# A change to a kernel

A Trainium2 kernel in raw Bass. Each change is traced through the code before it is run; then its result is given, and at the end why.

## The inputs

From the reference program:

~~~python
D_MODEL = 1024
BATCH = 1
SEQ = 256
DEPTH = 1
SSD_EXPAND = 2
D_INNER = SSD_EXPAND * D_MODEL
SSD_HEAD_DIM = 64
SSD_HEADS = D_INNER // SSD_HEAD_DIM
SSD_GROUPS = 8
SSD_STATE = 128
SSD_CONV = 5
SSD_CHUNK = 128
CONV_DIM = D_INNER + 2 * SSD_GROUPS * SSD_STATE
ATTN_HEAD_DIM = 64
ATTN_Q_HEADS = D_MODEL // ATTN_HEAD_DIM
ATTN_KV_HEADS = 4
ATTN_WIDTH = ATTN_Q_HEADS * ATTN_HEAD_DIM
KV_WIDTH = ATTN_KV_HEADS * ATTN_HEAD_DIM
WINDOW = 128
BLOCK = 128
N_BUCKETS = 32
MAX_DISTANCE = 128
D_FF = 4 * D_MODEL
EPS = 1e-6
IN_SPLITS = (D_INNER, CONV_DIM, 2 * SSD_HEADS, ATTN_WIDTH, KV_WIDTH, KV_WIDTH, 2 * D_MODEL)
N_IN = sum(IN_SPLITS)
GRID_W = 64
N_HEADS = 8
HEAD_DIM = 64
ATTN_WIDTH_2 = N_HEADS * HEAD_DIM
CONV_WIDTH = D_MODEL // 2
CONV_K = 3
WIN_ROWS_MAX = 8
WIN_COLS = 16
Q_COL_BLOCK = 16
KEY_COL_SPAN = 32
D_FF_2 = 4 * D_MODEL
NEG_INF = -1e30
PROJ_SPLITS = [ATTN_WIDTH_2, ATTN_WIDTH_2, ATTN_WIDTH_2, CONV_WIDTH, CONV_WIDTH, CONV_WIDTH, D_MODEL]
def setup_inputs(seed=0):
    out = dict(first_inputs(seed))
    for name, value in second_inputs(seed + 1).items():
        if name != "x":
            out[name + "_2"] = value
    return out
def setup_inputs(seed=0):
    import zlib
    import numpy as np
    out = dict(_drawn_inputs(seed))
    spreads = {}
    factors = {'attn_sink': 8.0,
     'norm1_g_2': 4.884,
     'q_norm_g_2': 64.0,
     'k_norm_g_2': 64.0,
     'norm2_g_2': 35.408,
     'rpb_2': 8.0}
    for name, (base, spread) in spreads.items():
        noise = np.random.default_rng([zlib.crc32(name.encode()), seed]).standard_normal(out[name].shape)
        drawn = base * np.exp(spread * noise) if base else spread * noise
        out[name] = __import__('jax').numpy.asarray(drawn.astype(out[name].dtype))
    for name, factor in factors.items():
        out[name] = (out[name] * factor).astype(out[name].dtype)
    return out
~~~

## The kernel

This version passes the check below. Parts that the changes do not touch are left out, as marked.

~~~python
from contextlib import ExitStack
import concourse.bass as bass
# ... lines 3 to 8 stand in the diff
P = 128
TOK = 256
RT = TOK // P
D = 1024
EPS = 1e-6
NEG = -1e30
D_INNER = 2048
HEADS = 32
GROUPS = 8
PER_GROUP = HEADS // GROUPS
GW = D_INNER // GROUPS
# ... lines 20 to 25 left out
HD = 64
# ... lines 27 to 33 left out
GRID_W = 64
# ... lines 35 to 59 left out
S_WO2 = 111
S_MI2 = 115
S_MO2 = 131
SLOTS = 147
# ... lines 64 to 70 stand in the diff
    PARAM_AT[_name] = (sum(w for n, w in PARAMS[:len(PARAM_AT)]), _width)
PARAM_COLS = sum(w for _, w in PARAMS)
STRETCHES = [
    ("q", S_Q, "feat", 4), ("kv", S_KV, "kv", 2), ("dt", S_DT, "dt", 1), ("xbc", S_XBC, "feat", 16),
# ... lines 75 to 94 left out
def build(nc, w_stream, w_dt, x_in, params_in, table_in, onehot_in, gate_bias_in, post_in, rpb_in,
# ... lines 96 to 98 left out
    with ctx:
        base = (nc.sbuf_base + 31) // 32 * 32
        def at(name, shape, offset, dt=F32):
            return nc.alloc_sbuf_tensor_at(name, shape, dt, offset=base + offset)
# ... lines 103 to 106 left out
        def param(name):
            first, width = PARAM_AT[name]
            return params[:, first:first + width]
        ident = param("ident")
        flip = param("flip")
        tri = param("tri").rearrange("p (m k) -> p m k", m=4)
        gain = param("gain").rearrange("p (n k) -> p n k", n=4)
        ssd_gain = param("ssd_gain")
        conv_w = param("conv_w").rearrange("p (t k) -> p t k", t=CONV_TAPS)
        conv_b = param("conv_b")
# ... lines 117 to 122 stand in the diff
            for s in shape[1:]:
                n *= s
            start = (top[0] + 31) // 32 * 32
            top[0] = start + 4 * n
            return at(name, shape, start)
        a_pos = scratch("a_pos", [P, 2 * HEADS])
        neg_sink = scratch("neg_sink", [P, Q_HEADS])
        dt = scratch("dt", [P, RT, 2 * HEADS])
        adt = scratch("adt", [P, RT, 2 * HEADS])
        sums = scratch("sums", [P, 4, HEADS])
# ... lines 133 to 135 left out
        row_scale = scratch("row_scale", [P, 3, 2])
        soft = scratch("soft", [P, 2, 6, 4])
        gstat = scratch("gstat", [P, 3, RT * GROUPS])
# ... lines 139 to 144 stand in the diff
        ot_hi = at("ot_hi", [P, 8, TOK], 100352, F32R)
        ot_lo = at("ot_lo", [P, 8, TOK], 108544, F32R)
        x = at("x", [P, RT, D], 100352)
# ... lines 148 to 152 left out
        xtok = at("xtok", [P, RT, D_INNER], 159584)
# ... lines 154 to 160 left out
        prob_t1 = [at(f"prob_t1_{i}", [P, RT, 4, P], 124928 + 4096 * i) for i in range(2)]
        onehot = at("onehot", [33, REL_W], 133120)
        table = at("table", [33, Q_HEADS], 135168)
# ... lines 164 to 172 stand in the diff
        yt_lo = at("yt_lo", [P, 16, TOK], 133120, F32R)
        ff_hi = at("ff_hi", [P, 32, TOK], 116736, F32R)
        ff_lo = at("ff_lo", [P, 32, TOK], 149504, F32R)
# ... lines 176 to 194 left out
        ps = ctx.enter_context(nc.psum_tensor("ps", [P, 8, 512], F32))
        def sem(name):
            return ctx.enter_context(nc.semaphore(name))
        landed = [sem(f"piece_landed{i}") for i in range(RAW_RING)]
        hi_ready, lo_ready, piece_done = sem("hi_ready"), sem("lo_ready"), sem("piece_done")
        filled = [sem(f"bank_filled{b}") for b in range(8)]
        drained = [sem(f"bank_drained{b}") for b in range(8)]
        act_chain, dve_chain = sem("act_chain"), sem("dve_chain")
        x_landed = [sem(f"x_landed{r}") for r in range(RT)]
        params_landed, rel_landed = sem("params_landed"), sem("rel_landed")
        row_one, rel_saved, bias1_landed = sem("row_one"), sem("rel_saved"), sem("bias1_landed")
        pads_zero, a_ready = sem("pads_zero"), sem("a_ready")
        ssq_ready, meansq_ready, root_ready = sem("ssq_ready"), sem("meansq_ready"), sem("root_ready")
        hn_ready, turned_hi, x_ready = sem("hn_ready"), sem("turned_hi"), sem("x_ready")
        dt_neg, dt_exp, adt_ready, state_scaled = sem("dt_neg"), sem("dt_exp"), sem("adt_ready"), sem("state_scaled")
# ... lines 210 to 220 stand in the diff
        bias2_landed, bias2_masked = sem("bias2_landed"), sem("bias2_masked")
        hsq_copied, hsum_ready, hmean_ready, hroot_ready, qk_normed = (
            sem("hsq_copied"), sem("hsum_ready"), sem("hmean_ready"), sem("hroot_ready"), sem("qk_normed"))
        tap2_ready, conv2_ready, co_hi_ready, co_ready = (
            sem("tap2_ready"), sem("conv2_ready"), sem("co_hi_ready"), sem("co_ready"))
        scale_ready, wide_ready, row_ready = sem("scale_ready"), sem("wide_ready"), sem("row_ready")
        out_saved = sem("out_saved")
        uses, fills, where = [0] * 8, [0] * 8, {}
        def ready(eng, key):
            eng.wait_ge(*where[key][2])
        def emptied(eng, key):
            eng.wait_ge(drained[where[key][0]], where[key][1] + 1)
        def drain_of(key):
            return drained[where[key][0]], 1
# ... lines 235 to 238 left out
        def _(pe):
            def claim(key, b):
                if uses[b]:
                    pe.wait_ge(drained[b], uses[b])
                where[key] = [b, uses[b], None]
                uses[b] += 1
            def fill_of(key):
                b = where[key][0]
                fills[b] += 1
                where[key][2] = (filled[b], fills[b])
                return filled[b], 1
# ... lines 250 to 260 left out
            def stream(s):
                name, form, chunk, part, opens, closes = slots[s]
                hi, lo = w_hi[s % SPLIT_RING], w_lo[s % SPLIT_RING]
                pe.wait_ge(lo_ready, s + 1)
                if form == "acc":
                    a_hi, a_lo = gathered[name]
                    for n in range(2):
                        for r in range(RT):
# ... lines 269 to 277 left out
                            if closes and b < 3:
                                ins.then_inc(*fill_of((name, n, r)))
# ... lines 280 to 296 left out
                for half in range(2):
# ... lines 298 to 321 left out
                    elif closes:
                        ins.then_inc(*fill_of(key))
                if closes:
                    pair[0] ^= 1
            def turn_pairs(name, source, count, first=0):
                for j in range(first, first + count):
# ... lines 328 to 335 left out
                    ins.then_inc(*fill_of(key))
# ... lines 337 to 351 left out
            def scores(name, a, q_tile, k_tile, rows, n=4):
                for h in range(4):
# ... lines 354 to 360 left out
                    if h % 2:
                        ins.then_inc(*fill_of(key))
            def prob_turn(name, a, half, logit):
# ... lines 364 to 372 left out
                ins.then_inc(*fill_of(key))
            def values1(a):
# ... lines 375 to 381 left out
                ins.then_inc(*fill_of(("a1o", a)))
            def values2(a):
                claim(("a2o", a), 7)
                emptied(pe, ("a2p", a, 1))
                for place, h in enumerate(HEAD_ORDER):
                    head = 4 * (a % 2) + h
# ... lines 388 to 392 left out
                ins.then_inc(*fill_of(("a2o", a)))
            def conv_turn(c):
                pe.wait_ge(conv_silu, c + 1)
                for r in range(RT):
# ... lines 397 to 402 left out
                    ins.then_inc(*fill_of(key))
            def decay_sums():
                claim("sums", 7)
                pe.wait_ge(adt_ready, 1)
                for i, (m, c, d) in enumerate(((1, 0, 1), (0, 1, 0), (3, 1, 1), (2, 0, 0))):
                    ins = pe.matmul(ps[:, 7, i * HEADS:i * HEADS + HEADS], tri[:, m],
                                    adt[:, c, d * HEADS:d * HEADS + HEADS], start=True, stop=True)
                ins.then_inc(*fill_of("sums"))
# ... lines 411 to 423 stand in the diff
                for i in range(RT):
                    ins = pe.matmul(ps[:, 7, i * GW:i * GW + GW], btok[:, 1 - i, g * P:g * P + P],
                                    x_state[:, i, :], start=True, stop=True)
                ins.then_inc(*fill_of(("state", g)))
# ... lines 428 to 436 stand in the diff
                    ins = pe.matmul(ps[:, 7, c * P:c * P + P], bc[:, g, c * P:c * P + P],
                                    bc[:, 8 + g, c * P:c * P + P], start=True, stop=True)
                ins.then_inc(*fill_of(("cb", g)))
            def ssd_across(g):
                emptied(pe, ("state", g))
                claim(("off", g), 7)
                for i in range(RT):
                    ins = pe.matmul(ps[:, 7, i * GW:i * GW + GW], bc[:, 8 + g, i * P:i * P + P],
                                    state[:, i, :], start=True, stop=True)
                ins.then_inc(*fill_of(("off", g)))
            pe.wait_ge(params_landed, 16)
            norm_turn(0)
            for s in range(SLOTS):
                name, form, chunk, part, opens, closes = slots[s]
# ... lines 451 to 473 left out
                if s == 0:
# ... lines 475 to 477 left out
                    pe.matmul(ps[0:Q_HEADS, 4, :], table[:, :], onehot[:, :], start=True,
                              stop=True).then_inc(*fill_of("rel"))
# ... lines 480 to 485 left out
                if 0 <= s - 7 < 8:
# ... lines 487 to 493 left out
                    scores("a1", s - 7, lambda h: q_t[:, 4 * (g // 2) + h, :],
                           lambda h: k_t[:, g // 2, :], lambda h: slice(e * HD, e * HD + HD))
                if 0 <= s - 9 < 8:
# ... lines 497 to 502 stand in the diff
                    if s == 25:
                        pe.wait_ge(conv_silu, 8)
                    ssd_decay(s - 25, 0)
                    ssd_decay(s - 25, 1)
                    ssd_cb(s - 25)
                    ssd_decay(s - 25, 2)
                    ssd_decay(s - 25, 3)
                if 0 <= s - 26 < GROUPS:
# ... lines 511 to 521 left out
                if s == S_Q2 + 1:
# ... lines 523 to 526 left out
                    ins.then_inc(*fill_of("scale"))
# ... lines 528 to 576 left out
        def _(act):
            chain = [0]
            def link(ins):
                chain[0] += 1
                ins.then_inc(act_chain, 1)
                act.wait_ge(act_chain, chain[0])
            def split_hi(s):
# ... lines 584 to 586 left out
                act.activation(w_hi[s % SPLIT_RING][:, 0:width(s)], raw[s % RAW_RING][:, 0:width(s)],
                               ACT.Copy).then_inc(hi_ready, 1)
# ... lines 589 to 629 left out
            def prob_out(name, a, half, prob_t):
                key = (name + "p", a, half)
                ready(act, key)
                act.activation(prob_t[a % 2][:, :, 2 * half:2 * half + 2, :],
                               ps[:, 6 + half, :].rearrange("p (j h i) -> p j h i", j=2, h=2),
                               ACT.Copy).then_inc(*drain_of(key))
            def feed_forward(name, c):
                first = 8 * (name == "mi2") + c
                for half in range(2):
# ... lines 639 to 642 left out
                    act.activation(ff_tmp[half][:, :], ps[:, bank(key), :], ACT.Relu).then_inc(*drain_of(key))
                for half in range(2):
                    act.wait_ge(square_ready, 2 * first + half + 1)
                    act.activation(ff_hi[:, 4 * c + 2 * half:4 * c + 2 * half + 2, :],
                                   ff_tmp[half][:, :].rearrange("p (a b) -> p a b", a=2),
                                   ACT.Copy).then_inc(ff_hi_ready, 1)
# ... lines 649 to 657 left out
            for s in range(SLOTS):
                if s + AHEAD < SLOTS:
                    split_hi(s + AHEAD)
                name, form, chunk, part, opens, closes = slots[s]
                if s == 0:
                    ready(act, "rel")
                    act.activation(rel_row[:, :], ps[0:Q_HEADS, 4, :], ACT.Copy).then_inc(*drain_of("rel"))
                if s == 1:
                    act.activation(a_pos[:, :], param("a_log"), ACT.Exp).then_inc(a_ready, 1)
                if name == "q" and closes:
                    for half in range(2):
                        ready(act, ("q", chunk, half))
                        f = 4 * chunk + 2 * half
                        act.activation(q_t[:, f:f + 2, ::-1],
                                       ps[:, bank(("q", chunk, half)), :].rearrange("p (a b) -> p a b", a=2),
                                       ACT.Copy).then_inc(*drain_of(("q", chunk, half)))
                if name == "kv" and closes:
                    for half, dest in enumerate((k_t, v_tok)):
                        ready(act, ("kv", 0, half))
                        act.activation(dest[:, :, :],
                                       ps[:, bank(("kv", 0, half)), :].rearrange("p (a b) -> p a b", a=2),
                                       ACT.Copy).then_inc(*drain_of(("kv", 0, half)))
# ... lines 680 to 691 left out
                if name == "xbc" and closes:
# ... lines 693 to 700 left out
                    for half in range(2):
                        key = ("xbc", c, half)
                        ready(act, key)
                        act.activation(conv_in[k][:, 2 * half:2 * half + 2, PAD:PAD + TOK],
                                       ps[:, bank(key), :].rearrange("p (a b) -> p a b", a=2),
                                       ACT.Copy).then_inc(*drain_of(key))
# ... lines 707 to 712 left out
                if s >= 11 and (s - 11) % 2 == 0 and (s - 11) // 2 < 6:
# ... lines 714 to 719 left out
                    act.activation(dest, ps[:, 4, :], ACT.Copy).then_inc(*drain_of(("turn", c, 0)))
                if 0 <= s - 10 < 8:
# ... lines 722 to 724 left out
                    ready(act, ("a1o", a))
                    act.activation(ot_hi[e * HD:e * HD + HD, 4 * (g // 2):4 * (g // 2) + 4, r * P:r * P + P],
                                   ps[e * HD:e * HD + HD, 7, :].rearrange("p (h i) -> p h i", h=4),
                                   ACT.Copy).then_inc(ot_hi_ready, 1)
                if 0 <= s - 9 < 8:
                    prob_out("a1", s - 9, 0, prob_t1)
                    prob_out("a1", s - 9, 1, prob_t1)
                if s == 8:
# ... lines 733 to 738 stand in the diff
                        ready(act, key)
                        act.activation(zg[:, r, chunk * 512:chunk * 512 + 512], ps[:, bank(key), :],
                                       ACT.Silu).then_inc(*drain_of(key))
                if 0 <= s - 26 < GROUPS:
                    key = ("state", s - 26)
                    ready(act, key)
                    act.activation(state[:, :, :], ps[:, 7, :].rearrange("p (a b) -> p a b", a=2),
                                   ACT.Copy).then_inc(*drain_of(key))
                if 0 <= s - 25 < GROUPS:
                    for u in range(4):
                        key = ("decay", 4 * (s - 25) + u)
                        ready(act, key)
                        act.activation(decay[u][:, :, :],
                                       ps[:, 5 + u % 2, :].rearrange("p (h l) -> p h l", h=4),
                                       ACT.Exp).then_inc(*drain_of(key))
# ... lines 754 to 764 left out
                if s == S_GATE + 7:
# ... lines 766 to 768 left out
                    act.activation(gates[:, :, :], gates[:, :, :], ACT.Sigmoid).then_inc(gate_ready, 1)
# ... lines 770 to 790 left out
                if name in ("q2", "k2") and closes:
# ... lines 792 to 794 left out
                    for r in range(RT):
# ... lines 796 to 802 left out
                        act.activation(ff_tmp[0][:, :], ps[:, bank(key), :],
                                       ACT.Square, scale=scale).then_inc(*drain_of(key))
# ... lines 805 to 807 left out
                if name == "v2" and closes:
                    for r in range(RT):
                        ready(act, ("v2", 0, r))
                        act.activation(v2[:, r, :], ps[:, bank(("v2", 0, r)), :],
                                       ACT.Copy, scale=row_scale[:, 0, r:r + 1]).then_inc(*drain_of(("v2", 0, r)))
                if s == 93:
                    for j in range(4):
                        key = ("qk", j)
                        ready(act, key)
                        act.activation(qk2_t[:, 2 * j:2 * j + 2, ::-1 if j < 2 else 1],
                                       ps[:, bank(key), :].rearrange("p (a b) -> p a b", a=2),
                                       ACT.Copy, scale=qk_gain[:, j // 2:j // 2 + 1]).then_inc(*drain_of(key))
                if 0 <= s - 95 < 4:
                    exps(s - 95, logit2, 8, False)
                if 0 <= s - 97 < 4:
# ... lines 823 to 825 left out
                    act.activation(o2_hi[:, 2 * g:2 * g + 2, r * P:r * P + P],
                                   ps[:, 7, 0:2 * P].rearrange("p (h i) -> p h i", h=2),
                                   ACT.Copy).then_inc(ot_hi_ready, 1)
# ... lines 829 to 836 left out
                if s == S_CH2 + 4:
                    act.wait_ge(conv2_ready, 1)
                    act.activation(co_hi[:, :, :], acc2[:, :, :], ACT.Copy).then_inc(co_hi_ready, 1)
# ... lines 840 to 856 left out
        def _(dve):
            chain = [0]
            def link(ins):
                chain[0] += 1
                ins.then_inc(dve_chain, 1)
                dve.wait_ge(dve_chain, chain[0])
# ... lines 863 to 897 left out
            def mix_lo(j):
                for q in range(4):
# ... lines 900 to 902 left out
                    dve.tensor_tensor(ht_lo[:, 2 * q:2 * q + 2, :],
                                      ps[:, bank(key), :].rearrange("p (a b) -> p a b", a=2),
                                      ht_hi[:, 2 * q:2 * q + 2, :].bitcast(F32),
                                      ALU.subtract).then_inc(*drain_of(key))
            def post_norm(name, which):
                for i in range(4):
# ... lines 909 to 919 left out
                    dve.tensor_tensor(hn[:, r, cols], ps[:, i, :], g_post[:, which, cols],
                                      ALU.mult).then_inc(*drain_of((name, n, r)))
# ... lines 922 to 926 left out
                for n in range(2):
                    for r in range(RT):
                        cols = slice(n * 512, n * 512 + 512)
                        emptied(dve, (name, n, r))
                        dve.scalar_tensor_tensor(x[:, r, cols], hn[:, r, cols], rstd[:, r:r + 1],
                                                 x[:, r, cols], ALU.mult, ALU.add).then_inc(x_ready, 1)
            def add_residual(name):
                for n in range(2):
                    for r in range(RT):
# ... lines 936 to 943 left out
                        ins.then_inc(*drain_of((name, n, r)))
            def softmax_max(name, a, logit, bias, sink):
# ... lines 946 to 948 left out
                for half in range(2):
                    key = (name + "s", a, half)
                    ready(dve, key)
                    dve.scalar_tensor_tensor(logit[k][:, 2 * half:2 * half + 2, :],
                                             ps[:, 4 + half, :].rearrange("p (h j) -> p h j", h=2),
                                             HD ** -0.5, bias(half), ALU.mult,
                                             ALU.add).then_inc(*drain_of(key))
# ... lines 956 to 963 left out
                dve.tensor_tensor(soft[:, k, 2, :], soft[:, k, 1, :], sink,
                                  ALU.subtract).then_inc(negmax_ready, 1)
# ... lines 966 to 1011 left out
                            ins.then_inc(conv_tapped, 1)
            def per_head(values, count, first=None):
                return values.unsqueeze(2).to_broadcast([P, count, HD])
# ... lines 1015 to 1041 stand in the diff
                for i in range(RT):
                    ins = dve.tensor_tensor(y_off[:, i].rearrange("p (h d) -> p h d", h=PER_GROUP),
                                            ps[:, 7, i * GW:i * GW + GW].rearrange("p (h d) -> p h d", h=PER_GROUP),
                                            per_head(sums[:, i, 4 * g:4 * g + 4], 4), ALU.mult)
                ins.then_inc(*drain_of(("off", g)))
                emptied(dve, ("off", g))
                emptied(dve, ("y", g))
                link(dve.tensor_tensor(xtok[:, :, cols], xtok[:, :, cols], y_off[:, :, :], ALU.add))
# ... lines 1050 to 1053 left out
            def feed_forward(name, c):
# ... lines 1055 to 1059 left out
                for half in range(2):
                    dve.wait_ge(ff_hi_ready, 2 * first + half + 1)
                    f = 4 * c + 2 * half
                    dve.tensor_tensor(ff_lo[:, f:f + 2, :], ff_tmp[half][:, :].rearrange("p (a b) -> p a b", a=2),
                                      ff_hi[:, f:f + 2, :].bitcast(F32), ALU.subtract).then_inc(ff_ready, 1)
            def mix(j, dest, first, second):
                for n in range(2):
                    for r in range(RT):
# ... lines 1068 to 1072 left out
                        dve.tensor_tensor(own, ps[:, 2 * n + r, :], own, ALU.mult).then_inc(*drain_of(key))
                        emptied(dve, key)
                        emptied(dve, (first, n, r))
                        dve.tensor_tensor(a, a, b, ALU.add).then_inc(mixed_ready, 1)
            def gate_first(name, dest, half):
                for n in range(2):
                    for r in range(RT):
                        ready(dve, (name, n, r))
                        v = dest[:, r, half * D + n * 512:half * D + n * 512 + 512]
                        dve.tensor_tensor(v, ps[:, 2 * n + r, :], v, ALU.mult).then_inc(*drain_of((name, n, r)))
# ... lines 1083 to 1091 left out
            for s in range(SLOTS):
# ... lines 1093 to 1095 left out
                name, form, chunk, part, opens, closes = slots[s]
                if s == S_DT:
# ... lines 1098 to 1101 left out
                    ins.then_inc(*drain_of("dt"))
# ... lines 1103 to 1111 left out
                if s >= 11 and (s - 11) % 2 == 0 and (s - 11) // 2 < 6:
# ... lines 1113 to 1116 left out
                    dve.tensor_copy(dest, ps[:, 5, :]).then_inc(*drain_of(("turn", c, 1)))
                if 0 <= s - 10 < 8:
# ... lines 1119 to 1123 left out
                    dve.tensor_tensor(ot_lo[rows, tiles, r * P:r * P + P],
                                      ps[rows, 7, :].rearrange("p (h i) -> p h i", h=4),
                                      ot_hi[rows, tiles, r * P:r * P + P].bitcast(F32),
                                      ALU.subtract).then_inc(*drain_of(("a1o", a)))
# ... lines 1128 to 1137 left out
                    softmax_divide(s - 8, logit1, 0, True)
                if s == 9:
                    emptied(dve, "sums")
                    for i in range(2):
# ... lines 1142 to 1151 stand in the diff
                    ssd_gate(s - 26)
# ... lines 1153 to 1158 stand in the diff
                        v = gates[:, r, chunk * 512:chunk * 512 + 512]
                        dve.tensor_tensor(v, ps[:, bank(key), :], v, ALU.add).then_inc(*drain_of(key))
                if s == 35:
                    dve.wait_ge(gsq_ready, 16)
                    mean(GW, gstat[:, 1, :], gstat[:, 0, :]).then_inc(gmean_ready, 1)
                if s == 36:
                    dve.wait_ge(groot_ready, 1)
                    link(dve.reciprocal(gstat[:, 1, :], gstat[:, 2, :]))
# ... lines 1167 to 1174 left out
                if s == S_SO - 1:
                    dve.wait_ge(gate_ready, 1)
# ... lines 1177 to 1197 left out
                if s == S_Q2 + 1:
                    ready(dve, "scale")
                    dve.tensor_copy(scale_row[:, 0, :], ps[:, 4, 0:TOK]).then_inc(*drain_of("scale"))
                    emptied(dve, "scale")
                    link(dve.tensor_tensor(scale_row[:, 1, :], scale_row[:, 0, :], scale_row[:, 0, :], ALU.mult))
                if name in ("cb2", "cc2") and closes:
                    dest, power = (cb2, 0) if name == "cb2" else (cc2, 1)
                    for half in range(2):
                        key = (name, 0, half)
                        ready(dve, key)
                        dve.tensor_tensor(dest[:, 2 * half:2 * half + 2, :],
                                          ps[:, bank(key), :].rearrange("p (a b) -> p a b", a=2),
                                          scale_row[:, power, :].unsqueeze(1).to_broadcast([P, 2, TOK]),
                                          ALU.mult).then_inc(*drain_of(key))
                if name in ("q2", "k2") and closes:
                    part_of = 0 if name == "q2" else 1
                    for r in range(RT):
                        emptied(dve, (name, 0, r))
                        o = (2 * part_of + r) * HEADS2
                        dve.tensor_reduce(hstat[:, 0, o:o + HEADS2],
                                          ff_tmp[0][:, :].rearrange("p (h d) -> p h d", h=HEADS2), AX_X,
                                          ALU.add).then_inc(hsum_ready, 1)
                if s == S_K2 + 1:
                    dve.wait_ge(hsum_ready, 4)
                    mean(HD, hstat[:, 1, :], hstat[:, 0, :]).then_inc(hmean_ready, 1)
# ... lines 1223 to 1230 left out
                if 0 <= s - 97 < 4:
# ... lines 1232 to 1234 left out
                    dve.tensor_tensor(o2_lo[:, 2 * g:2 * g + 2, r * P:r * P + P],
                                      ps[:, 7, 0:2 * P].rearrange("p (h i) -> p h i", h=2),
                                      o2_hi[:, 2 * g:2 * g + 2, r * P:r * P + P].bitcast(F32),
                                      ALU.subtract).then_inc(*drain_of(("a2o", a)))
# ... lines 1239 to 1247 left out
                if name == "ch2" and closes:
                    emptied(dve, ("cc2", 0, 0)), emptied(dve, ("cc2", 0, 1))
                    dve.wait_ge(pads_zero, 2)
                    for half in range(2):
# ... lines 1252 to 1254 left out
                        dve.tensor_tensor(z2[:, f, 1:1 + TOK],
                                          ps[:, bank(key), :].rearrange("p (a b) -> p a b", a=2),
                                          cc2[:, f, :], ALU.mult).then_inc(*drain_of(key))
# ... lines 1258 to 1266 left out
                if s == S_CH2 + 4:
                    dve.wait_ge(co_hi_ready, 1)
                    dve.tensor_tensor(co_lo[:, :, :], acc2[:, :, :], co_hi[:, :, :].bitcast(F32),
                                      ALU.subtract).then_inc(co_ready, 1)
# ... lines 1271 to 1288 left out
        def _(pool):
# ... lines 1290 to 1297 left out
            emptied(pool, "rel")
            pool.dma_start(rel_scratch, rel_row[:, :]).then_inc(rel_saved, 16)
            pool.wait_ge(rel_saved, 16)
# ... lines 1301 to 1317 stand in the diff
                for i in range(RT):
                    pool.tensor_tensor(x_state[:, i, :].rearrange("p (h d) -> p h d", h=4),
                                       xtok[:, 1 - i, g * GW:g * GW + GW].rearrange("p (h d) -> p h d", h=4),
                                       sums[:, 2 + i, 4 * g:4 * g + 4].unsqueeze(2).to_broadcast([P, 4, HD]),
                                       ALU.mult).then_inc(x_state_ready, 1)
            pool.wait_ge(conv_silu, 8)
            pool.wait_ge(adt_ready, 1)
# ... lines 1325 to 1335 stand in the diff
                pool.dma_start(g_post[:, i, :], post_in[i].partition_broadcast(P)).then_inc(post_landed, 16)
            pool.wait_ge(piece_done, S_Q2)
            for z in (0, 1 + TOK):
# ... lines 1339 to 1353 left out
            for r in range(RT):
                v = bias2[:, r, :, :].rearrange("p h (a b) -> p (h a) b", b=GRID_W)
                pool.tensor_tensor(v, v, mask2.unsqueeze(1).to_broadcast([P, 4 * HEADS2, GRID_W]),
                                   ALU.add).then_inc(bias2_masked, 1)
def packed(inputs):
# ... lines 1359 to 1388 left out
    at = np.arange(P)
    k, l = at[:, None], at[None, :]
    col = GRID_W - 1 - at % GRID_W
    first = np.clip(col - 8, 0, GRID_W - 16)[:, None]
    cols = np.arange(GRID_W)[None, :]
    par = {
        "ident": np.eye(P), "flip": np.eye(P)[::-1], "tri": np.concatenate([k <= l, k >= l, k > l, k < l], 1),
        "gain": np.concatenate([feat(f[n]) for n in ("pre_mix_norm", "pre_mlp_norm", "norm1_g_2", "norm2_g_2")], 1),
# ... lines 1397 to 1399 left out
        "conv_w2": f["conv_w_2"].reshape(3, 4, P).transpose(2, 0, 1).reshape(P, -1),
        "qk_gain": np.stack([np.concatenate([f[n].reshape(-1)] * 2) for n in ("q_norm_g_2", "k_norm_g_2")], 1),
        "dt_bias": rows(f["dt_bias"]), "a_log": rows(f["a_log"]), "d_skip": rows(f["d_skip"]),
# ... lines 1403 to 1408 stand in the diff
    far = 8 + (np.log((np.maximum(dist, 1) / 8).astype(np.float32)) / np.float32(np.log(16.0)) * 8).astype(np.int32)
    bucket = np.where(rel > 0, 16, 0) + np.where(dist < 8, dist, np.minimum(far, 15))
    onehot = np.zeros((33, REL_W), np.float32)
    onehot[bucket, np.arange(REL_W)] = 1.0
    onehot[32] = np.where(dist > 128, NEG, 0.0)
# ... lines 1414 to 1432 left out
~~~

## The check

Each version is built for the chip and then run in the instruction-level simulator with its race detector on. The run must end, and the outputs must be finite and agree with the reference within bounds. A version can fail by a data race, a semaphore race, a deadlock, NaN or inf, wrong values, a read of memory that it has not written, or a refusal by the build. The simulator fills memory that was never written with NaN and refuses most reads of bytes that still belong to an earlier tile. The race detector takes semaphore waits and drains, with what follows from them, as order. Queue order serves between TensorE's matmuls and transposes, except in the row-tile case below; on another engine it does not order a compute instruction's write after an earlier compute instruction's read, whatever the distance. It also counts as data races, when nothing orders them, two engines on one PSUM bank and 32-partition quadrant, reads included; two matmuls from different row tiles of one tiling mode into one bank and quadrant; and two Pool instructions in which different Q7 cores both read or both write the same 16 partitions, the cores being counted from each operand's start partition. A wait on an engine's compute instruction covers its earlier compute instructions. Most reads of SBUF or PSUM bytes last written under another tensor's name are refused, padding included.

## Change 1, to the kernel above

~~~diff
--- before.py
+++ after.py
@@ -3,6 +3,8 @@
 from concourse import mybir
 F32 = mybir.dt.float32
 F32R = mybir.dt.float32r
+BF16 = mybir.dt.bfloat16
+FAR_BELOW = -2.0 ** 100
 ALU = mybir.AluOpType
 ACT = mybir.ActivationFunctionType
 AX_X = mybir.AxisListType.X
@@ -64,7 +66,7 @@
 PARAMS = [
     ("ident", P), ("flip", P), ("tri", 4 * P), ("gain", 32), ("ssd_gain", 16), ("conv_w", 5 * 32), ("conv_b", 32),
     ("conv_w2", 12), ("qk_gain", 2), ("dt_bias", 64), ("a_log", 64), ("d_skip", 32), ("sink", 16),
-    ("mask2", GRID_W),
+    ("mask2", GRID_W), ("quad", 26),
 ]
 PARAM_AT = {}
 for _name, _width in PARAMS:
@@ -117,6 +119,7 @@
         conv_w2 = param("conv_w2").rearrange("p (t k) -> p t k", t=3)
         qk_gain = param("qk_gain")
         mask2 = param("mask2")
+        quad = param("quad")
         top = [73728 + 4 * PARAM_COLS]
         def scratch(name, shape):
             n = 1
@@ -139,6 +142,9 @@
         hstat = scratch("hstat", [P, 3, 2 * RT * HEADS2])
         y_off = scratch("y_off", [P, RT, GW])
         junk = at("junk", [P, GW], 157760)
+        below = at("below", [P, P], top[0], BF16)
+        wrong = at("wrong", [P, 2, P], 158784, BF16)
+        top[0] += 2 * P
         assert top[0] <= 83968, top[0]
         ht_hi = at("ht_hi", [P, 8, TOK], 83968, F32R)
         ht_lo = at("ht_lo", [P, 8, TOK], 92160, F32R)
@@ -164,9 +170,16 @@
         rel_row = at("rel_row", [Q_HEADS, REL_W], 137216)
         zg = at("zg", [P, RT, D_INNER], 175968)
         gates = at("gates", [P, RT, 2 * D], 192352)
-        decay_in = [at(f"decay_in{i}", [P, PER_GROUP, P], 141376 + 2048 * i) for i in range(3)]
-        decay = [at(f"decay{i}", [P, PER_GROUP, P], 147520 + 2048 * i) for i in range(4)]
-        cb_mask = at("cb_mask", [P, 2, RT, P], 155712)
+        decay = [at(f"decay{i}", [P, PER_GROUP, P], 141376 + 2048 * i) for i in range(4)]
+        x_dt = [at(f"x_dt{i}", [P, GW], 149568 + 1024 * i) for i in range(4)]
+        cb = at("cb", [P, RT, P], 153664)
+        adt_wide = at("adt_wide", [P, 4, 4, HEADS], 175968)
+        cum_hi = at("cum_hi", [P, 4, P], 178016, F32R)
+        cum_lo = at("cum_lo", [P, 4, P], 180064)
+        cum_sign = at("cum_sign", [P, 4, P], 182112)
+        cum = at("cum", [P, 4, P], 198496)
+        cum_l = [at("cum_l0", [P, 2, PER_GROUP, P], 194400, F32R), at("cum_l1", [P, 2, PER_GROUP, P], 202592, F32R)]
+        cum_s = [at("cum_s0", [P, 4, P], 206688, F32R), at("cum_s1", [P, 4, P], 155712, F32R)]
         state = at("state", [P, 2, GW], 208736)
         x_state = at("x_state", [P, 2, GW], 210784)
         yt_hi = at("yt_hi", [P, 16, TOK], 116736, F32R)
@@ -210,11 +223,13 @@
         negmax_ready, exp_ready, prob_ready, ot_hi_ready = (
             sem("negmax_ready"), sem("exp_ready"), sem("prob_ready"), sem("ot_hi_ready"))
         conv_tap0, conv_tapped, conv_silu = sem("conv_tap0"), sem("conv_tapped"), sem("conv_silu")
-        decay_in_ready, decay_scaled, x_state_ready = (
-            sem("decay_in_ready"), sem("decay_scaled"), sem("x_state_ready"))
+        decay_scaled, x_dt_ready, x_state_ready = sem("decay_scaled"), sem("x_dt_ready"), sem("x_state_ready")
+        adt_wide_ready, cum_hi_ready, tables_ready, cum_s_ready = (
+            sem("adt_wide_ready"), sem("cum_hi_ready"), sem("tables_ready"), sem("cum_s_ready"))
         gated, gsq_ready, gmean_ready, groot_ready, y_normed = (
             sem("gated"), sem("gsq_ready"), sem("gmean_ready"), sem("groot_ready"), sem("y_normed"))
-        gate_bias_landed, gate_ready = sem("gate_bias_landed"), sem("gate_ready")
+        gate_bias_landed, gate_bias_rest, gate_ready = (
+            sem("gate_bias_landed"), sem("gate_bias_rest"), sem("gate_ready"))
         mixed_ready, post_landed = sem("mixed_ready"), sem("post_landed")
         relu_ready, square_ready, ff_hi_ready, ff_ready = (
             sem("relu_ready"), sem("square_ready"), sem("ff_hi_ready"), sem("ff_ready"))
@@ -411,13 +426,13 @@
             def ssd_diagonal(g):
                 claim(("y", g), 4)
                 pe.wait_ge(decay_scaled, 4 * (g + 1))
+                pe.wait_ge(x_dt_ready, 4 * (g + 1))
                 for c in range(RT):
                     for h in range(PER_GROUP):
                         o = c * GW + h * HD
-                        f = g * GW + h * HD
                         for d in range(2):
                             ins = pe.matmul(ps[:, 4, o:o + HD], decay[2 * c + d][:, h, :],
-                                            xtok[:, c, f:f + HD], start=d == 0, stop=d == 1)
+                                            x_dt[2 * c + d][:, h * HD:h * HD + HD], start=d == 0, stop=d == 1)
                 ins.then_inc(*fill_of(("y", g)))
                 claim(("state", g), 7)
                 pe.wait_ge(x_state_ready, 2 * (g + 1))
@@ -428,9 +443,18 @@
             def ssd_decay(g, u):
                 i = 4 * g + u
                 claim(("decay", i), 5 + u % 2)
-                pe.wait_ge(decay_in_ready, i + 1)
-                pe.matmul(ps[:, 5 + u % 2, :], tri[:, 2 + u % 2], decay_in[i % 3][:, :, :],
-                          start=True, stop=True).then_inc(*fill_of(("decay", i)))
+                pe.wait_ge(cum_s_ready, g + 1)
+                pe.matmul(ps[:, 5 + u % 2, :], below[:, :],
+                          wrong[:, u % 2].unsqueeze(1).to_broadcast([P, PER_GROUP, P]), start=True, stop=False)
+                pe.matmul(ps[:, 5 + u % 2, :], cum_s[g % 2][:, u, :], cum_l[u // 2][:, u % 2, :, :],
+                          start=False, stop=True).then_inc(*fill_of(("decay", i)))
+            def cumulate():
+                claim("cum", 5)
+                pe.wait_ge(adt_wide_ready, 1)
+                for u in range(4):
+                    ins = pe.matmul(ps[:, 5, u * P:u * P + P], adt_wide[:, u].rearrange("p q h -> p (q h)"),
+                                    tri[:, u % 2], start=True, stop=True)
+                ins.then_inc(*fill_of("cum"))
             def ssd_cb(g):
                 claim(("cb", g), 7)
                 for c in range(RT):
@@ -497,6 +521,8 @@
                     prob_turn("a1", s - 9, 1, logit1)
                 if s == 8:
                     decay_sums()
+                if s == 17:
+                    cumulate()
                 if 0 <= s - 26 < GROUPS:
                     ssd_diagonal(s - 26)
                 if 0 <= s - 25 < GROUPS:
@@ -733,6 +759,10 @@
                     ready(act, "sums")
                     act.activation(sums[:, :, :], ps[:, 7, 0:4 * HEADS].rearrange("p (a b) -> p a b", a=4),
                                    ACT.Exp).then_inc(*drain_of("sums"))
+                if s == 18:
+                    ready(act, "cum")
+                    act.activation(cum_hi[:, :, :], ps[:, 5, :].rearrange("p (u l) -> p u l", u=4),
+                                   ACT.Copy).then_inc(cum_hi_ready, 1)
                 if name == "z" and closes:
                     for r in range(RT):
                         key = ("z", chunk, r)
@@ -1015,27 +1045,37 @@
             def ssd_skip(g):
                 cols = slice(g * GW, g * GW + GW)
                 ready(dve, ("y", g))
+                dve.wait_ge(x_dt_ready, 4 * (g + 1))
                 dve.wait_ge(x_state_ready, 2 * (g + 1))
                 for c in range(RT):
                     v = xtok[:, c, cols].rearrange("p (h d) -> p h d", h=PER_GROUP)
                     link(dve.tensor_tensor(v, v, per_head(param("d_skip")[:, 4 * g:4 * g + 4], 4), ALU.mult))
                 dve.tensor_tensor(xtok[:, :, cols], ps[:, 4, :].rearrange("p (c f) -> p c f", c=2),
                                   xtok[:, :, cols], ALU.add).then_inc(*drain_of(("y", g)))
-            def ssd_masks(g):
-                ready(dve, ("cb", g))
-                for d in range(2):
-                    ins = dve.tensor_tensor(cb_mask[:, d], ps[:, 7, 0:2 * P].rearrange("p (c l) -> p c l", c=2),
-                                            tri[:, d].unsqueeze(1).to_broadcast([P, RT, P]), ALU.mult)
-                ins.then_inc(*drain_of(("cb", g)))
-                emptied(dve, ("cb", g))
+            def ssd_cb(g):
+                key = ("cb", g)
+                ready(dve, key)
+                dve.tensor_copy(cb[:, :, :], ps[:, 7, 0:2 * P].rearrange("p (c l) -> p c l", c=2)
+                                ).then_inc(*drain_of(key))
+                emptied(dve, key)
             def ssd_scale(g, u):
-                c, d = u // 2, u % 2
                 emptied(dve, ("decay", 4 * g + u))
-                for h in range(PER_GROUP):
-                    col = d * HEADS + 4 * g + h
-                    ins = dve.scalar_tensor_tensor(decay[u][:, h, :], decay[u][:, h, :], dt[:, c, col:col + 1],
-                                                   cb_mask[:, d, c, :], ALU.mult, ALU.mult)
-                ins.then_inc(decay_scaled, 1)
+                dve.tensor_tensor(decay[u][:, :, :], decay[u][:, :, :],
+                                  cb[:, u // 2, :].unsqueeze(1).to_broadcast([P, PER_GROUP, P]),
+                                  ALU.mult).then_inc(decay_scaled, 1)
+            def decay_tables():
+                dve.wait_ge(cum_hi_ready, 1)
+                dve.tensor_tensor(cum_lo[:, :, :], ps[:, 5, :].rearrange("p (u l) -> p u l", u=4),
+                                  cum_hi[:, :, :].bitcast(F32), ALU.subtract).then_inc(*drain_of("cum"))
+                link(dve.tensor_scalar(cum_sign[:, :, :], cum_hi[:, :, :].bitcast(F32), quad[:, 0:1], None, ALU.mult))
+                emptied(dve, "cum")
+                link(dve.scalar_tensor_tensor(cum[:, :, :], cum_lo[:, :, :], quad[:, 1:2], cum_sign[:, :, :],
+                                              ALU.mult, ALU.add))
+                for c in range(RT):
+                    for j in range(PER_GROUP):
+                        ins = dve.tensor_scalar(cum_l[c][:, :, j, :], cum[:, 2 * c:2 * c + 2, :],
+                                                quad[:, 2 + j:3 + j], quad[:, 6 + j:7 + j], ALU.mult, ALU.add)
+                ins.then_inc(tables_ready, 1)
             def ssd_gate(g):
                 cols = slice(g * GW, g * GW + GW)
                 ready(dve, ("off", g))
@@ -1142,10 +1182,20 @@
                         ins = dve.tensor_tensor(sums[:, 2 + i, :], sums[:, 2 + i, :],
                                                 dt[:, 1 - i, (1 - i) * HEADS:(1 - i) * HEADS + HEADS], ALU.mult)
                     ins.then_inc(state_scaled, 1)
+                if s == 16:
+                    dve.tensor_scalar(below[:, :], ident, FAR_BELOW, None, ALU.mult)
+                    dve.tensor_copy(wrong[:, :, :], tri[:, 2:4])
+                    for c in range(RT):
+                        for d in range(2):
+                            ins = dve.tensor_copy(adt_wide[:, 2 * c + d], adt[:, c, d * HEADS:d * HEADS + HEADS]
+                                                  .unsqueeze(1).to_broadcast([P, 4, HEADS]))
+                    ins.then_inc(adt_wide_ready, 1)
+                if s == 18:
+                    decay_tables()
                 if 0 <= s - 26 < GROUPS:
                     ssd_skip(s - 26)
                 if 0 <= s - 25 < GROUPS:
-                    ssd_masks(s - 25)
+                    ssd_cb(s - 25)
                     for u in range(4):
                         ssd_scale(s - 25, u)
                 if 0 <= s - 26 < GROUPS:
@@ -1153,6 +1203,8 @@
                 if name == "gate" and closes:
                     if chunk == 0:
                         dve.wait_ge(gate_bias_landed, 32)
+                    if chunk == 1:
+                        dve.wait_ge(gate_bias_rest, 32)
                     for r in range(RT):
                         key = ("gate", chunk, r)
                         ready(dve, key)
@@ -1301,17 +1353,20 @@
             pool.dma_start(bias1[:, :, :], bass.AP(tensor=rel_scratch.tensor, offset=0,
                                                    ap=[[1, P], [REL_W, Q_HEADS], [1, BIAS_W]])
                            ).then_inc(bias1_landed, 16)
-            def decay_inputs(g):
+            def decay_rows(g):
+                if g >= 2:
+                    ready(pool, ("decay", 4 * (g - 2) + 3))
+                pool.tensor_scalar(cum_s[g % 2][:, :, :], cum[:, :, :], quad[:, 10 + g:11 + g],
+                                   quad[:, 18 + g:19 + g], ALU.mult, ALU.add).then_inc(cum_s_ready, 1)
+            def step_inputs(g):
+                if g:
+                    ready(pool, ("y", g - 1))
                 for u in range(4):
-                    c, d = u // 2, u % 2
-                    i = 4 * g + u
-                    if i >= 3:
-                        ready(pool, ("decay", i - 3))
-                    col = d * HEADS + 4 * g
-                    pool.tensor_tensor(decay_in[i % 3][:, :, :],
-                                       adt[:, c, col:col + 4].unsqueeze(2).to_broadcast([P, 4, P]),
-                                       tri[:, d].unsqueeze(1).to_broadcast([P, 4, P]),
-                                       ALU.mult).then_inc(decay_in_ready, 1)
+                    c, col = u // 2, u % 2 * HEADS + 4 * g
+                    pool.tensor_tensor(x_dt[u][:, :].rearrange("p (h d) -> p h d", h=4),
+                                       xtok[:, c, g * GW:g * GW + GW].rearrange("p (h d) -> p h d", h=4),
+                                       dt[:, c, col:col + 4].unsqueeze(2).to_broadcast([P, 4, HD]),
+                                       ALU.mult).then_inc(x_dt_ready, 1)
             def state_inputs(g):
                 if g:
                     ready(pool, ("state", g - 1))
@@ -1325,11 +1380,21 @@
             pool.wait_ge(state_scaled, 1)
             for c in range(6):
                 emptied(pool, ("turn", c, 0)), emptied(pool, ("turn", c, 1))
+            pool.wait_ge(tables_ready, 1)
             for r in range(RT):
-                pool.dma_start(gates[:, r, :], gate_bias_in.partition_broadcast(P)).then_inc(gate_bias_landed, 16)
+                pool.dma_start(gates[:, r, 0:512], gate_bias_in[0:512].partition_broadcast(P)
+                               ).then_inc(gate_bias_landed, 16)
+            decay_rows(0)
             for g in range(GROUPS):
-                decay_inputs(g)
+                step_inputs(g)
                 state_inputs(g)
+                if g + 1 < GROUPS:
+                    decay_rows(g + 1)
+            pool.wait_ge(cum_s_ready, GROUPS)
+            ready(pool, ("decay", 4 * GROUPS - 1))
+            for r in range(RT):
+                pool.dma_start(gates[:, r, 512:], gate_bias_in[512:].partition_broadcast(P)
+                               ).then_inc(gate_bias_rest, 16)
             pool.wait_ge(piece_done, S_SO)
             pool.dma_start(x[:, :, :], x_in.rearrange("(r p) n -> p r n", p=P)).then_inc(post_landed, 16)
             for i in range(2):
@@ -1403,6 +1468,12 @@
         "sink": rows(f["attn_sink"]),
         "mask2": np.where((cols >= first) & (cols < first + 16), 0.0, NEG),
     }
+    q, head = at // HEADS, at % HEADS
+    place = head[:, None] % PER_GROUP == np.arange(PER_GROUP)[None]
+    group = head[:, None] // PER_GROUP == np.arange(GROUPS)[None]
+    upper = (q < 2)[:, None]
+    par["quad"] = np.concatenate([np.choose(q, [1, 0, -1, 0])[:, None], np.choose(q, [0, 1, 0, -1])[:, None],
+                                  place & upper, place & ~upper, group & ~upper, group & upper], 1)
     params = np.concatenate([np.asarray(par[n], np.float32).reshape(P, w) for n, w in PARAMS], 1)
     rel = np.arange(REL_W) - 255
     dist = np.abs(rel)
~~~

### Trace

1. Hunks in order.
- Names: BF16, FAR_BELOW; params gains `quad` (26 columns).
- Buffers: `below`, `wrong` (bf16); `decay` moves to 141376; `x_dt`, `cb`, `adt_wide`, `cum_hi/lo/sign`, `cum`, `cum_l`, `cum_s` are new; `decay_in`, `cb_mask` go.
- Semaphores: x_dt_ready, adt_wide_ready, cum_hi_ready, tables_ready, cum_s_ready, gate_bias_rest are new; decay_in_ready goes.
- PE: `ssd_diagonal` reads `x_dt`; `ssd_decay` becomes two accumulated matmuls; `cumulate` uses bank 5 at s=17.
- ACT: `cum_hi` at s=18.
- DVE: `ssd_cb`, `ssd_scale`, `decay_tables`, s=16 block, second gate-bias wait.
- Pool: `decay_rows`, `step_inputs`, split gate-bias DMA.
- Host: `quad`.

2. Scratch space. PARAM_COLS goes from 1262 to 1288, so top starts at 73728+5152=78880. a_pos 256, neg_sink 64, dt 512, adt 512, sums 512 give 80736. row_scale takes 32 with rounding, soft 192, gstat 192, hstat 384, y_off 2048: 83584, plus lines 133-135. `below` adds 256: 83840. The limit 83968 leaves 128 bytes for the hidden lines; three statistics of up to 32 bytes take 96. The total cannot be closed from the printed lines; it is a small residual risk.

3. The other addresses. `gates` covers 192352 to 208736, row 0 ending at 200544. `cum_l0` 194400-198496, `cum` 198496-200544, `cum_l1` 202592-206688, `cum_s0` 206688-208736. Columns 0:512 of the rows are 192352-194400 and 200544-202592, disjoint from all four. `cum_s1` is 155712-157760, junk to 158784, `wrong` to 159296, xtok from 159584. `decay` ends at 149568, x_dt at 153664, `cb` at 154688. None of these collide among themselves. Which attention or conv buffers used these bytes before s=16 is in lines left out.

4. Values. Does the factorised exponent equal the old one? The old sum for d=0 ran over m<k<=l, which is C[l]-C[m]; for d=1 over l<=k<m, the same difference of reverse sums. `cumulate` gives C in row 32q+h for each of four q. `cum` = lo\*quad1 + hi\*quad0 gives hi, lo, -hi, -lo for q=0..3. `cum_l` rows of matching place hold C[l] above and 1 below; `cum_s` rows of group g hold 1 above and -C[m] below. The product selects head 4g+j and sums to C[l]-C[m]. Quad columns: 0, 1, 2-5, 6-9, 10-17, 18-25, total 26, matching every slice.

5. Mask. `below` is -2^100 on the diagonal, exact in bf16; `wrong[:, d]` is k>l or k<l, the complement of the kept triangle. Exp of about -1.3e30 gives 0, so `cb` needs no mask and no inf arises. The first matmul has start=True, the second start=False over the same 512 columns of the bank; the Trainium skill's PSUM page says the bits set by the first make the second add. Each matmul has both operands of one dtype. dt moves from decay rows to `x_dt[2*c+d]`, and `step_inputs` uses the same c=u//2, d=u%2.

6. `cumulate` and bank 5. The four matmuls write disjoint column blocks, each start and stop, so cleared bits lose no data. ACT waits the fill, then DVE does `dve.wait_ge(cum_hi_ready, 1)` before reading bank 5, so the two reads never meet. DVE alone drains the claim, once, after ACT's read; the next claimant waits for that count.

7. RAW on DVE in `decay_tables`. `cum_lo` is covered by `emptied(dve, "cum")`, `cum_sign` by its link, `cum` by its link before the eight `cum_l` writes. At s=16 `adt` was written by DVE much earlier; s=9's `emptied(dve, "sums")` follows PE's wait on adt_ready, so it is ordered. `below` and `wrong` precede the adt_wide_ready increment on the same engine, and PE waits it at s=17.

8. zg over the tables. zg row 0 starts at 175968, over `adt_wide`, then `cum_hi`, `cum_lo`, and from 182112 `cum_sign`. By 512-column chunks, with z apparently closing at s=24, 26, 28, 30, chunk 0 touches only `adt_wide`, read by PE earlier. Chunk 1 overwrites `cum_hi`: DVE reads, tables_ready, Pool, cum_s_ready, PE decay at s=25, then the z fill at 26 that ACT waits for. Closed by `pe.wait_ge(cum_s_ready, g + 1)`.

9. Pool loop by hand. rows(0); g=0: step, state, rows(1) with no wait; g=1: step waits y(0), state waits state(0), rows(2) waits decay 3. PE s=25 needs cum_s_ready 1; s=26 needs x_dt_ready 4, x_state 2, cum_s_ready 2, all without PE s=26's later work. s=27 needs 8, 4 and 3, reachable after y(0), state(0), decay 3. Last: g=7 makes x_dt_ready 32, and cum_s_ready ends at 8. No cycle.

10. WAR in that loop. `cum_s[g%2]` rewrite waits decay 4(g-2)+3, the last reader. `x_dt` waits y(g-1). `ssd_skip` overwrites xtok after x_dt_ready 4(g+1) and x_state_ready 2(g+1), replacing the old PE read. `cb` is rewritten after ready(cb(g+1)), which PE issues behind diag(g), which waited decay_scaled 4(g+1): ordered. ACT's next `decay[u]` write waits a fill behind diag(g).

11. Gate bias. The rest DMA lands on `cum`, `cum_l` and `cum_s0`. It waits cum_s_ready 8 (Pool's own reads) and decay 31 (PE reads). Chunk 1 waits `gate_bias_rest` for 32, the full total of two DMAs, so no partial count passes; decay 31 is filled at s=32, before gate chunk 1 closes, and depends on no gate drain from that chunk.

12. Legality. Pool touches only SBUF; DVE and ACT read PSUM with one PSUM input each; all operands start at partition 0. Pool writing F32R is new; the Trainium skill does not say anything against it.

13. Forecast. No printed line gives a race, cycle or wrong number. The riskiest new access is the gate-bias DMA over `cum_l` and `cum_s0`, closed by `ready(pool, ("decay", 4 * GROUPS - 1))`. Residual risk lies in hidden earlier occupants of the table bytes and the tight scratch assert. A pass is expected.

Verdict before the run: it passes the check (chance of passing: 75 in 100).

### Result

The version passed the check.

## Why change 1 passed

A near version produced NaN or inf:

~~~text
NonfiniteError: dt.float32@ps_set+2560:[[4096, 128], [1, 512]]_acted has 954 nonfinite elements, 1.4556884765625%
~~~

From that version to this one (the hunks that bear on the fault; 2 others are left out):

~~~diff
--- before.py
+++ after.py
@@ -4,4 +4,6 @@
 F32 = mybir.dt.float32
 F32R = mybir.dt.float32r
+BF16 = mybir.dt.bfloat16
+FAR_BELOW = -2.0 ** 100
 ALU = mybir.AluOpType
 ACT = mybir.ActivationFunctionType
@@ -141,4 +143,7 @@
         y_off = scratch("y_off", [P, RT, GW])
         junk = at("junk", [P, GW], 157760)
+        below = at("below", [P, P], top[0], BF16)
+        wrong = at("wrong", [P, 2, P], 158784, BF16)
+        top[0] += 2 * P
         assert top[0] <= 83968, top[0]
         ht_hi = at("ht_hi", [P, 8, TOK], 83968, F32R)
@@ -440,6 +445,8 @@
                 claim(("decay", i), 5 + u % 2)
                 pe.wait_ge(cum_s_ready, g + 1)
+                pe.matmul(ps[:, 5 + u % 2, :], below[:, :],
+                          wrong[:, u % 2].unsqueeze(1).to_broadcast([P, PER_GROUP, P]), start=True, stop=False)
                 pe.matmul(ps[:, 5 + u % 2, :], cum_s[g % 2][:, u, :], cum_l[u // 2][:, u % 2, :, :],
-                          start=True, stop=True).then_inc(*fill_of(("decay", i)))
+                          start=False, stop=True).then_inc(*fill_of(("decay", i)))
             def cumulate():
                 claim("cum", 5)
@@ -1046,17 +1053,15 @@
                 dve.tensor_tensor(xtok[:, :, cols], ps[:, 4, :].rearrange("p (c f) -> p c f", c=2),
                                   xtok[:, :, cols], ALU.add).then_inc(*drain_of(("y", g)))
-            def ssd_masks(g):
-                ready(dve, ("cb", g))
-                for d in range(2):
-                    ins = dve.tensor_tensor(cb_mask[:, d], ps[:, 7, 0:2 * P].rearrange("p (c l) -> p c l", c=2),
-                                            tri[:, d].unsqueeze(1).to_broadcast([P, RT, P]), ALU.mult)
-                ins.then_inc(*drain_of(("cb", g)))
-                emptied(dve, ("cb", g))
+            def ssd_cb(g):
+                key = ("cb", g)
+                ready(dve, key)
+                dve.tensor_copy(cb[:, :, :], ps[:, 7, 0:2 * P].rearrange("p (c l) -> p c l", c=2)
+                                ).then_inc(*drain_of(key))
+                emptied(dve, key)
             def ssd_scale(g, u):
-                c, d = u // 2, u % 2
                 emptied(dve, ("decay", 4 * g + u))
-                dve.scalar_tensor_tensor(decay[u][:, :, :], decay[u][:, :, :], 1.0,
-                                         cb_mask[:, d, c, :].unsqueeze(1).to_broadcast([P, PER_GROUP, P]),
-                                         ALU.min, ALU.mult).then_inc(decay_scaled, 1)
+                dve.tensor_tensor(decay[u][:, :, :], decay[u][:, :, :],
+                                  cb[:, u // 2, :].unsqueeze(1).to_broadcast([P, PER_GROUP, P]),
+                                  ALU.mult).then_inc(decay_scaled, 1)
             def decay_tables():
                 dve.wait_ge(cum_hi_ready, 1)
@@ -1179,4 +1184,6 @@
                     ins.then_inc(state_scaled, 1)
                 if s == 16:
+                    dve.tensor_scalar(below[:, :], ident, FAR_BELOW, None, ALU.mult)
+                    dve.tensor_copy(wrong[:, :, :], tri[:, 2:4])
                     for c in range(RT):
                         for d in range(2):
~~~

The factorised product gives `C[l]-C[m]` for every pair, both triangles alike. On the unwanted one the difference has the opposite sign, so with decaying steps it is positive and can exceed what fp32 `Exp` holds.

The change adds the mask before the exponential: `pe.matmul(ps[:, 5 + u % 2, :], below[:, :], ...)` with `start=True, stop=False` puts `FAR_BELOW`, about -1.27e30, on exactly the pairs of `wrong`. The second matmul, `start=False`, adds onto it, and `Exp` gives 0 there. The addition rests on the Trainium skill's PSUM page: the first matmul sets the written bits, and a later one without `first_mm` accumulates where they are set.

The near version had the single matmul with `start=True`, and repaired the result afterwards in `ssd_scale` with `ALU.min` against 1.0 and `cb_mask`. That is too late for the check: `ps_set+2560` is 5 × 512, bank 5, and `_acted` points to an activation of that bank; the only one whose PSUM input the printed hunks change is `Exp` on an even `u`, so 954 of its elements were nonfinite as soon as they were produced. The deciding rule comes from the message: a nonfinite activation result fails there, whatever a later minimum does. The old kernel multiplied `adt` by one triangle, `tri[:, d]`, and contracted it with another, `tri[:, 2 + u % 2]`; together they kept the exponent a sum over the wanted range only, empty on the unwanted pairs.

On a chip. No chip run of this version is shown, and a pass in the simulator leaves that open.

The trace in hindsight. Step 5 decided it: it found `wrong` to be the complement of the kept triangle, `FAR_BELOW` to send `Exp` to 0, and the second matmul to accumulate. Step 4 proved the factorised difference but did not remark that its unmasked half is positive, which is what the near version ran into. 

Step 2's three hidden statistics and step 8's z slots 24, 26, 28 and 30 were guesses from left-out lines; step 11's timing of gate chunk 1 and step 3's earlier occupants rest on such lines too. The pass settles the space assert with its 128 bytes, the acceptance by the build of Pool writing F32R, and the earlier occupants as far as the simulator checks them.

To carry over. When a masked sum in an exponent is replaced by a difference of cumulative sums, check the sign of the difference on the masked-out pairs, and that the mask acts before `Exp`: a clamp after it does not remove the nonfinite result.
